# A change to a kernel

A Trainium2 kernel in raw Bass. Each change is traced through the code before it is run; then its result is given, and at the end why.

## The inputs

From the reference program:

~~~python
D_MODEL = 1024
BATCH = 1
SEQ = 512
DEPTH = 2
MLA_HEADS = 6
MLA_Q_RANK = 384
MLA_KV_RANK = 256
MLA_NOPE = 64
MLA_ROPE = 32
MLA_QK = MLA_NOPE + MLA_ROPE
MLA_V = 64
DIFF_HEADS = 4
DIFF_QK = 64
DIFF_V = 2 * DIFF_QK
GQA_HEADS = 6
GQA_KV_HEADS = 2
GQA_GROUP = GQA_HEADS // GQA_KV_HEADS
GQA_DIM = 64
GRID_W = 64
Q_BLOCK = 128
ROPE_THETA = 10000.0
EPS = 1e-6
FFN_HIDDEN = -(-(8 * D_MODEL) // (3 * 256)) * 256
IN_SIZES = [
    MLA_Q_RANK, MLA_KV_RANK, MLA_ROPE,
    DIFF_HEADS * 2 * DIFF_QK, DIFF_HEADS * 2 * DIFF_QK, DIFF_HEADS * DIFF_V,
    GQA_HEADS * GQA_DIM, GQA_KV_HEADS * GQA_DIM, GQA_KV_HEADS * GQA_DIM,
]
IN_WIDTH = sum(IN_SIZES)
IN_OFFSETS = [int(v) for v in np.cumsum(IN_SIZES)[:-1]]
MIX_WIDTH = MLA_HEADS * MLA_V + DIFF_HEADS * DIFF_V + GQA_HEADS * GQA_DIM
DEPTH_2 = 1
CTX_LEN = 256
CHUNK = 64
GLA_HEADS = 4
GLA_DK = D_MODEL // 2
GLA_DV = D_MODEL
GLA_DK_HEAD = GLA_DK // GLA_HEADS
GLA_DV_HEAD = GLA_DV // GLA_HEADS
GLA_RANK = 16
def setup_inputs(seed=0):
    out = dict(first_inputs(seed))
    for name, value in second_inputs(seed + 1).items():
        if name != "x":
            out[name + "_2"] = value
    return out
def setup_inputs(seed=0):
    import zlib
    import numpy as np
    out = dict(_drawn_inputs(seed))
    spreads = {}
    factors = {'mla_q_norm': 8.0,
     'mla_kv_norm': 5.486,
     'mla_q_gain': 8.0,
     'mla_k_gain': 8.0,
     'gqa_q_gain': 8.0,
     'gqa_k_gain': 8.0,
     'mlstm_conv_w_2': 7.554,
     'mlstm_conv_b_2': 8.0,
     'mlstm_norm_g_2': 3.428}
    for name, (base, spread) in spreads.items():
        noise = np.random.default_rng([zlib.crc32(name.encode()), seed]).standard_normal(out[name].shape)
        drawn = base * np.exp(spread * noise) if base else spread * noise
        out[name] = jnp.asarray(drawn.astype(out[name].dtype))
    for name, factor in factors.items():
        out[name] = (out[name] * factor).astype(out[name].dtype)
    return out
~~~

## The kernel

This version passes the check below. Parts that the changes do not touch are left out, as marked.

~~~python
import numpy as np
from contextlib import ExitStack
import concourse.bass as bass
from concourse import mybir
F32 = mybir.dt.float32
ALU = mybir.AluOpType
ACT = mybir.ActivationFunctionType
AX = mybir.AxisListType
D, S, L, P = 1024, 512, 2, 128
KT, TT = D // P, S // P
EPS = 1e-6
AH, AR, AC, AN, AQK, AV = 6, 384, 256, 64, 96, 64
RD = AQK - AN
BH, BD, BV = 4, 64, 128
GH, GK, GD = 6, 2, 64
IN_W = AR + AC + RD + 3 * BH * BV + (GH + 2 * GK) * GD
MIX = AH * AV + BH * BV + GH * GD
# ... lines 18 to 30 left out
class Program:
    def __init__(self, engine, chain=None):
        self.e, self.chain, self.seen = engine, chain, {}
    def more(self, sem, k=1):
        self.seen[sem] = self.seen.get(sem, 0) + k
        self.e.wait_ge(sem, self.seen[sem])
    def do(self, ins, sem=None):
        sem = sem or self.chain
        ins.then_inc(sem, 1)
        self.more(sem)
    def also(self, sem):
        self.e.sem_inc(sem, 1)
    def release(self, sem):
        self.also(sem)
        self.seen[sem] = self.seen.get(sem, 0) + 1
# ... lines 46 to 57 left out
def build(nc, A, out):
    ctx = ExitStack()
    with ctx:
        def sb(name, shape, dt=F32):
            return ctx.enter_context(nc.sbuf_tensor(name, shape, dt))
# ... lines 63 to 92 left out
        rsg = sb("rsg", [P, TT])
        den = sb("den", [P, 1])
        emc = sb("emc", [P, 2, TT, NH2])
        mrow = sb("mrow", [NH2, 2, 4, 6])
        U32 = mybir.dt.uint32
        tri = C[:, 2560:2816].bitcast(U32).rearrange("p (a b) -> p a b", a=2)
        tribias = C[:, 0:256].rearrange("p (a b) -> p a b", a=2)
        pick = C[0:NH2, 256:768].rearrange("p (a b) -> p a b", a=NH2)
# ... lines 101 to 107 stand in the diff
        ssO = sb("ssO", [P, TT, BH])
        krt = sb("krt", [P, TT, RD])
        NSLOT, SLOT = 3, 4096
        with ExitStack() as mixing:
            U = mixing.enter_context(nc.sbuf_tensor("U", [P, KT, 768], F32))
            R = mixing.enter_context(nc.sbuf_tensor("R", [P, 26624], F32))
            ring = mixing.enter_context(nc.sbuf_tensor("ring", [P, NSLOT, SLOT], F32))
        with ExitStack() as parts:
# ... lines 116 to 136 left out
        raws = sb("raws", [P, 2, FP])
        wH = sb("wH", [P, 2, FP], FR)
        wL = sb("wL", [P, 2, FP], FR)
        T = R[:, 0:4608].rearrange("p (t c) -> p t c", t=TT)
        Tg = R[:, 4608:6656].rearrange("p (t c) -> p t c", t=TT)
        V = R[:, 6656:10752].rearrange("p (t c) -> p t c", t=TT)
        vtmp = R[:, 10752:11904].rearrange("p (a c) -> p a c", a=2)
        ptmp = R[:, 11904:12288].rearrange("p (a c) -> p a c", a=2)
# ... lines 145 to 152 stand in the diff
        Pb = R[:, 24576:25600].rearrange("p (a c) -> p a c", a=2)
        PTb = R[:, 25600:26624].rearrange("p (a c) -> p a c", a=2)
        TA = U[:, :, :].rearrange("p a c -> p (a c)")[:, 0:TT * 1152].rearrange("p (t c) -> p t c", t=TT)
        O = T[:, :, 0:BH * BV]
        xin = R[:, 0:TT * D].rearrange("p (t c) -> p t c", t=TT)
        cT = QK[:, 8:13, :]
        ropeT = QK[0:RD, 5, :]
        def x_high(k):
# ... lines 161 to 179 stand in the diff
        def pair_items(p_):
            i = p_ // TT
            if FAMILY[p_] == "diff":
                return [("dq%d" % i, "dk%d" % i)]
            if FAMILY[p_] == "gqa":
                return [("gq%d" % (i - BH), "gk")]
            i = 2 * (i - BH - GH // 2)
            return [("mq%d" % h, "mk%d" % h) for h in (i, i + 1)]
        def items_needed(p_):
            return max(ITEMS.index(item) for q_k in pair_items(p_) for item in q_k) + 1
        def banks_filled(p_):
            return min(p_, N_DIFF) + 2 * max(p_ - N_DIFF, 0)
        VA, VB, VG = 0, AH * AV, AH * AV + BH * BV
# ... lines 193 to 249 left out
                                          R[0:NH2, m_rows + 768:m_rows + 1536])]
        rM = [R[0:NH2, m_rows + 1536:m_rows + 2304],
              R[0:NH2, m_rows + 2304:m_rows + 3072]]
        rT = R[0:NH2, at:at + 768]
        ctxin = R[:, 14208:16256].rearrange("p (t c) -> p t c", t=CT)
        ctxT = R[:, 16256:18304].rearrange("p (k c) -> p k c", k=KT)
        U0 = U[:, :, 0:256]
        psum = [ctx.enter_context(nc.psum_tensor(f"ps{i}", [P, 512], F32)) for i in range(4)]
# ... lines 258 to 264 stand in the diff
        Tg4 = Tg[:, :, 0:GH * GD].rearrange("p t (i s c) -> p t i s c", s=GK, c=GD)
        PX = [spare[:, 0, :].rearrange("p (a c) -> p a c", a=2), spare[:, 1, :].rearrange("p (a c) -> p a c", a=2), Pb]
        PT = [PTb, SQ[:, :, 0:512]]
        ADA = [(m, 0) for m in range(16)] + [(m, 1) for m in range(16)] + [(m, 0) for m in range(16, 48)]
        ADA_FIRST, N_ADA = 5, len(ADA) // L
        const_in = sem("const_in")
        fg_in = [sem(f"fg_in{l}") for l in range(L)]
        x_in = sem("x_in")
# ... lines 273 to 293 left out
        qk_full, qk_high, qk_ready = sem("qk_full"), sem("qk_high"), sem("qk_ready")
        combined, sums_inverted, weighted = sem("combined"), sem("sums_inverted"), sem("weighted")
        pt_full, pt_act, pt_dve = sem("pt_full"), sem("pt_act"), sem("pt_dve")
        v_full, v_done, ot_full, ot_done = sem("v_full"), sem("v_done"), sem("ot_full"), sem("ot_done")
# ... lines 298 to 327 left out
        WO = [[(0, 384), (384, 768), (768, 1024)], [(0, 256), (256, 512), (512, 768), (768, 1024)]]
        HK = FT // 2
        NF = FT + 2 * KT
        FFN_W = [(A["w_gate_up"][0], A["w_down"][0]), (A["w_gate_up"][1], A["w_down"][1]),
                 (A["w_ffn_in_2"][0], A["w_ffn_out_2"][0])]
        f_by = []
        before = []
# ... lines 335 to 343 stand in the diff
                + [("gqa_q", G0, GH // 2 * GD), ("gqa_q", G0 + GH // 2 * GD, GH // 2 * GD), ("gqa_kv", G0 + GH * GD, 2 * GK * GD)]
                + quarter_pieces("latent", 0, c1)
                + quarter_pieces("diff_v", c1 + 2 * BH * BV, BH * BV))
        L_PIECES = [len(W_IN) + 2 + len(WO[l]) for l in range(L)]
        def piece_parts(i, n):
            h = SLOT // 2
            return [ring_parts[:, i, o:o + KT * n].rearrange("p (k c) -> p k c", k=KT) for o in (h, 0)]
# ... lines 351 to 375 left out
        def second_pieces():
# ... lines 377 to 391 left out
            for m in range(KT):
                yield lambda i, m=m: [
                    (slot(i, KT, P, n * KT * P), cols(src, a + m * P, a + (m + 1) * P))
                    for n, (src, a) in enumerate(((w, O_BR), (A["w_br_gla_2"][0], 0), (w, O_BR + D), (A["w_br_mlstm_2"][0], 0)))]
# ... lines 396 to 417 left out
        def rotate(vp, v, t, Tt, inv, tmp, H, d_, g, tab, ready, l, nq, axial):
            ta, tb = tmp[:, 0, :], tmp[:, 1, :]
            for j, (h0, h1) in enumerate(((0, nq), (nq, H))):
# ... lines 421 to 433 left out
        def gla_order(d):
            return list(range(12)) if d == 0 else [3, 2, 1, 0] + list(range(11, 3, -1))
# ... lines 436 to 446 left out
        def finish_act(act, ap, ab, f):
            ysb = R[:, 14208:14208 + TT * D].rearrange("p (t c) -> p t c", t=TT)
            for t in range(TT):
                for half in range(2):
                    bank = ab.take(act)
                    ap.do(f(ysb[:, t, half * 512:(half + 1) * 512], bank[:, :], ACT.Copy), a_free)
# ... lines 453 to 455 left out
        def _(pool):
# ... lines 457 to 475 left out
            def head_gains(l):
                for j, (q, dim, dst) in enumerate([("mla_q_gain", AQK, gA), ("diff_q_gain", BD, gB), ("gqa_q_gain", GD, gG)]):
# ... lines 478 to 480 left out
                for j, nm in enumerate(["diff_lq1", "diff_lk1", "diff_lq2", "diff_lk2"]):
# ... lines 482 to 489 left out
            def vectors():
                for j, c in enumerate((A["c_2"][0], A["c_ctx_2"])):
                    pool.dma_start(cvec[:, :, j], by_feature(c), allow_slow_non_contiguous=True).then_inc(c_in, 16)
            def more_vectors():
                vector(bada[:, :], by_feature(A["b_ada_2"][0]))
                for j, nm in enumerate(["norm1_g_2", "norm2_g_2", "final_g_2", "gla_norm_g_2", "mlstm_norm_g_2"]):
# ... lines 496 to 500 left out
                    vector(bdec[:, d, :], by_feature(A["gla_b_dec_2"][0, d]))
                vector(bgate[:, :], A["mlstm_b_gate_2"][0].rearrange("g h -> h g"))
            def low_part(l, j):
                n_ = W_IN[j][2]
                i = piece_landed(l, j)[0]
                high, low = piece_parts(i, n_)
                pg.more(piece_high)
# ... lines 508 to 514 stand in the diff
                o = O[:, t, :].rearrange("p (h d) -> p h d", h=BH)
                pg.do(nc.gpsimd.tensor_tensor(o, o, bc(ssO[:, t, :], BV, 2), ALU.mult))
                pg.do(nc.gpsimd.tensor_tensor(o, o, bc(gO[:, l, :], BH, 1), ALU.mult), o_ready)
            def conditioning(l):
                pool.wait_ge(cs_ready, 1)
                for a in range(l * N_ADA, (l + 1) * N_ADA):
                    w = ada_half(a)
                    pool.wait_ge(ada_in[a % 2], 16 * (a // 2 + 1))
# ... lines 523 to 528 left out
            between = [tables, lambda: head_gains(0), lambda: head_gains(1), vectors, lambda: feature_gains(1)]
            for l in range(L):
                for j in range(len(W_IN)):
                    low_part(l, j)
                    if l == 0 and j < len(between):
                        between[j]()
# ... lines 535 to 545 left out
                for p_ in range(N_DIFF, N_PAIR):
                    weigh(l, p_)
                    if p_ in OUTPUT_NORM_AT:
                        if p_ == OUTPUT_NORM_AT[0]:
                            pg.more(diff_inv_ready)
                        output_norm(l, OUTPUT_NORM_AT.index(p_))
# ... lines 552 to 566 left out
        def _(pe):
            pp = Program(pe)
            ab, db = Banks(A_BANKS, a_full, a_free), Banks(D_BANKS, d_full, d_free)
# ... lines 570 to 578 left out
            def mm(o, a, b, first, last):
                return nc.tensor.matmul(o, a, b, start=first, stop=last)
            def group(ring_, o, pairs):
                for k, (a, b) in enumerate(pairs):
                    ins = mm(o, a, b, k == 0, k == len(pairs) - 1)
                return ins
            def transposes(views, rows_):
                bank = ab.fill(pe)
                for t, v in enumerate(views):
# ... lines 588 to 604 left out
            def spread_roots(n):
                bank = db.fill(pe)
                pp.more(diag_ready)
                mm(bank[:, 0:n], ones[:, :], dg[:, 0:n], True, True).then_inc(d_full, 1)
# ... lines 609 to 624 left out
            def part_transposes(l, item, released):
                nonlocal item_at
                n = ITEMS.index(item)
                bank, h = ITEM_BANK[n], int(item[-1]) if item != "gk" else GH // 2
                pe.wait_ge(*released)
                for t in range(TT):
                    if item[0] == "m":
                        at_ = h * AQK + (AH * AQK if item[1] == "k" else 0)
                        v_ = TA[:, t, at_:at_ + AQK]
                    elif item[0] == "d":
                        v_ = T[:, t, (512 if item[1] == "k" else 0) + h * P:][:, 0:P]
                    else:
                        v_ = Tg[:, t, h * P:(h + 1) * P]
                    ins = nc.tensor.transpose(bank[0:item_rows(item), t * P:(t + 1) * P], v_, ident[:, :])
                ins.then_inc(qk_full, 1)
                item_at += 1
                assert item_at == l * len(ITEMS) + n + 1
            def attend(l):
                done = l * len(ITEMS)
# ... lines 644 to 650 stand in the diff
                        if item == "gk":
                            pe.wait_ge(gT_ready, (l + 1) * TT)
                        if item == "mq0":
                            pe.wait_ge(aT_ready, (l + 1) * TT)
                        bank = id(ITEM_BANK[n])
                        part_transposes(l, item, released[bank])
                        released[bank] = (qk_ready, done + n + 1)
                def scores(p_):
                    a, t = first + p_, p_ % TT
                    if a >= 2:
                        pe.wait_ge(s_exp, a - 1)
                    pe.wait_ge(qk_ready, done + items_needed(p_))
                    q_k, o, tok = pair_items(p_), SP[a % 2], slice(t * P, (t + 1) * P)
                    if len(q_k) == 1:
                        (qh, ql), (kh, kl) = [ITEM_SLOTS[item] for item in q_k[0]]
                        for n, (q, k) in enumerate(((qh, kh), (qh, kl), (ql, kh))):
# ... lines 667 to 669 left out
                    else:
                        for c in range(2):
                            (qh, ql), (kh, kl) = [ITEM_SLOTS[item] for item in q_k[c]]
                            for n, (q, k) in enumerate(((qh, kh), (qh, kl), (ql, kh))):
                                ins = mm(o[:, c, :], QKP[0:AQK, q, tok], QKP[0:AQK, k, :], n == 0, n == 2)
                    ins.then_inc(s_full, 1)
                def probabilities(p_):
                    a = first + p_
                    if FAMILY[p_] == "diff":
                        pe.wait_ge(combined, l * N_DIFF + p_ + 1)
                    else:
                        pe.wait_ge(weighted, l * (N_PAIR - N_DIFF) + p_ - N_DIFF + 1)
                    for c in range(1 if FAMILY[p_] == "diff" else 2):
                        bank = A_BANKS[c]
                        pe.wait_ge(*released[id(bank)])
                        for s_ in range(TT):
                            ins = nc.tensor.transpose(bank[:, s_ * P:(s_ + 1) * P], PX[a % 3][:, c, s_ * P:(s_ + 1) * P], ident[:, :])
                        ins.then_inc(pt_full, 1)
                        released[id(bank)] = (pt_act, a + 1) if c == 0 else (pt_dve, l * (N_PAIR - N_DIFF) + p_ - N_DIFF + 1)
                def values(p_):
                    a, i, t = first + p_, p_ // TT, p_ % TT
# ... lines 691 to 697 stand in the diff
                        released[id(bank)] = (v_done, v0 + p_ + 1)
                        return
                    n = (p_ - N_DIFF) // TT
                    bank = D_BANKS[0]
                    pe.wait_ge(pt_dve, l * (N_PAIR - N_DIFF) + p_ - N_DIFF + 1)
                    if t == 0:
                        pe.wait_ge(*released[id(bank)])
                    for s_ in range(TT):
                        for c in range(2):
                            at_ = VG + c * GD if FAMILY[p_] == "gqa" else VA + (2 * (i - BH - GH // 2) + c) * AV
                            ins = mm(bank[c * AV:(c + 1) * AV, t * P:(t + 1) * P], V[:, s_, at_:at_ + AV],
                                     pt[:, c, s_ * P:(s_ + 1) * P], s_ == 0, s_ == TT - 1)
                    if t == TT - 1:
                        ins.then_inc(ot_full, 1)
                        released[id(bank)] = (ot_done, ot0 + n + 1)
                def diff_outputs(f):
                    bank = D_BANKS[1]
                    pe.wait_ge(*released[id(bank)])
                    if f == 0:
                        pe.wait_ge(o_ready, (l + 1) * TT)
                    for t in range(TT):
# ... lines 719 to 734 stand in the diff
                for bank in (*A_BANKS, D_BANKS[1]):
                    pe.wait_ge(*released[id(bank)])
                assert db.n % 2 == 1
            X = lambda k: xn[:, k, :]
            def layer(l):
                if l == 0:
                    norm_sums(X, TT, range(KT))
                spread_roots(S)
                unseen = KT
                for what, a, n in W_IN:
                    i = weights()
                    pp.more(piece_low)
                    high, low = piece_parts(i, n)
# ... lines 748 to 757 left out
                    def by_token(c, width):
                        for t in range(TT):
                            three(ab.fill(pe)[:, 0:width],
                                  lambda k: [x(k)[:, t * P:(t + 1) * P] for x in (x_high, x_low)],
                                  lambda k: [p_[:, k, c:c + width] for p_ in (high, low)])
                    if what == "latent":
                        for m in range(n // P):
                            three(ab.fill(pe)[:, :], lambda k: [p_[:, k, m * P:(m + 1) * P] for p_ in (high, low)],
                                  lambda k: [x_high(k), x_low(k)])
                        if n % P:
                            m = n // P * P
                            three(ab.fill(pe)[0:RD, :], lambda k: [p_[:, k, m:m + RD] for p_ in (high, low)],
# ... lines 770 to 775 left out
                        square_sum(0, 3, lambda k: QK[:, k, :], csq_ready)
                        square_sum(3, 5, lambda k: QK[:, k, :], csq_ready)
                        pe.wait_ge(a_free, rope_taken)
                        bank = ab.fill(pe)
                        for t in range(TT):
                            ins = nc.tensor.transpose(bank[:, t * RD:(t + 1) * RD], ropeT[:, t * P:(t + 1) * P], ident[0:RD, 0:RD])
                        ins.then_inc(a_full, 1)
                    if what == "diff_v" and a == V_AT:
# ... lines 784 to 789 stand in the diff
                    tokens(lambda k: cT[:, k, :], 3, slot(i, 3, 576), half * 288, 288)
                read_by.append((a_full, ab.n))
                i = weights()
                for half in range(2):
                    tokens(lambda k: cT[:, 3 + k, :], 2, slot(i, 2, 768), half * 384, 384)
                read_by.append((a_full, ab.n))
                attend(l)
                sums = None
                for a, e in WO[l]:
                    i = weights(3)
                    w = slot(i, 10, e - a)
                    for m in range((e - a) // P):
                        bank = db.fill(pe)
                        for n, k in enumerate(MIX_ORDER):
# ... lines 804 to 813 left out
            def ffn(l, sums):
# ... lines 815 to 818 left out
                def products(o, w, act_h, act_l, ks, first, last, on_tile=None):
                    for k in ks:
# ... lines 821 to 823 left out
                        mm(o, wh(k), act_h(k), first and k == ks[0], False)
# ... lines 825 to 886 left out
            def projections(gates_first=False):
# ... lines 888 to 892 left out
                def steps(name, m=0):
# ... lines 894 to 911 left out
                    for k, (a_, b_) in enumerate(pairs):
# ... lines 913 to 921 left out
            def some(steps, n):
                for _ in range(n):
                    next(steps, None)
# ... lines 925 to 935 left out
            def gla_scan(h, d, nxt):
                _, _, v_, _ = head(h)
                pp.more(qk_decayed)
                bank = db.fill(pe)
                for j in range(TT):
                    ins = mm(bank[:, j * P:(j + 1) * P], ki[:, d, j * P:(j + 1) * P], qd[:, d, j * P:(j + 1) * P], True, True)
                ins.then_inc(d_full, 1)
                key_transposes(kd[:, d, :])
                transposed = ab.n
# ... lines 945 to 954 stand in the diff
                pp.more(st_ready)
                for j in range(TT):
                    bank = db.fill(pe)
                    mm(bank[:, 0:DV], SC[:, d, j, :], v_[:, CT + j, 0:DV], True, False)
                    for half in range(2):
                        s_ = gla_order(d).index(4 + 2 * j + half)
                        ins = mm(bank[half * CH:(half + 1) * CH, 0:DV], qd[:, d, j * P + half * CH:j * P + (half + 1) * CH],
# ... lines 962 to 970 left out
            first = projections()
            for name, m in PROJECTIONS:
                run(first(name, m))
# ... lines 974 to 1015 left out
            def mlstm_scan(h, d, nxt):
# ... lines 1017 to 1024 left out
                between = nxt("v", (1, 4)[d])
                job(db, lambda b: b[:, :], [(sel, rWK[d][:, 256:768])])
                some(between, 3)
# ... lines 1028 to 1030 left out
                some(between, 2)
                job(db, lambda b: b[:, :], [(sel, rWI[d][:, :])])
                run(between)
# ... lines 1034 to 1043 left out
                between = nxt("v", 3) if d == 0 else nxt("gate", 0)
                for t in mlstm_order(d)[:-1]:
                    job(db, lambda b: b[:, 0:DV + 1], [(kdtm[:, t, :], v_[:, t, :])])
                    some(between, 2)
                pp.more(sc_ready)
                pp.more(st_ready)
                for j in range(TT):
                    s_ = mlstm_order(d).index(CT + j)
# ... lines 1052 to 1147 left out
        def _(act):
            ap = Program(act, act_step)
            ab = Banks(A_BANKS, a_full, a_free)
            f = nc.scalar.activation
            for k in range(KT):
                bank = ab.take(act)
                ap.do(f(xT[:, k, :], bank[:, :], ACT.Copy), a_free)
# ... lines 1155 to 1161 left out
            def root(nt=TT):
                bank = ab.take(act)
                ap.do(f(rt[:, 0:nt], bank[:, 0:nt], ACT.Sqrt, bias=eps[:, :], scale=1.0 / D), a_free)
# ... lines 1165 to 1172 left out
            def copy_out(dst, src, sem=None):
                ap.do(f(dst, src, ACT.Copy), sem)
            def high(l, item):
                n = ITEMS.index(item)
                act.wait_ge(qk_full, l * len(ITEMS) + n + 1)
                r = item_rows(item)
                ap.do(f(QKP[0:r, ITEM_SLOTS[item][0], :], ITEM_BANK[n][0:r, :], ACT.Copy), qk_high)
            def attend(l):
                first, pt0 = l * N_PAIR, l * banks_filled(N_PAIR)
                def exponentials(p_):
                    a = first + p_
                    act.wait_ge(s_max, a + 1)
# ... lines 1185 to 1216 stand in the diff
                if l == 0:
                    for k in range(KT):
                        square(k)
                root()
                pieces = iter(range(len(W_IN)))
                def split_next():
                    j = next(pieces, None)
                    if j is not None:
                        (i, landed), n = piece_landed(l, j), W_IN[j][2]
                        act.wait_ge(w_in[i], landed)
                        ap.do(f(piece_parts(i, n)[0], slot(i, KT, n), ACT.Copy), piece_high)
                split_next()
                for k in range(KT):
                    ap.more(scaled)
                    ap.do(f(x_high(k), Pb[:, k % 2, :], ACT.Copy), high_ready)
# ... lines 1232 to 1254 left out
                ap.do(f(rs[:, :, :], ss[:, :, :], ACT.Sqrt, bias=eps[:, :], scale=1.0 / BD))
                ap.do(f(rsG[:, :, :], ssG[:, :, :], ACT.Sqrt, bias=eps[:, :], scale=1.0 / GD), rt_ready)
# ... lines 1257 to 1264 left out
                for j, n in ((0, AR), (1, AC)):
                    bank = ab.take(act)
                    ap.do(f(PTb[:, j, :], bank[:, :], ACT.Sqrt, bias=eps[:, :], scale=1.0 / n), a_free)
# ... lines 1268 to 1270 left out
                for c in (0, 256):
# ... lines 1272 to 1274 left out
                        if t == 1:
                            split_next()
                    if c == 0:
                        for item in BESIDE[-2]:
                            high(l, item)
                if l == 0:
                    act.wait_ge(c_in, 32)
                    ap.do(f(cvec[:, :, :], cvec[:, :, :], ACT.Silu), cs_ready)
# ... lines 1283 to 1288 stand in the diff
                        copy_out(TA[:, t, half * 288:(half + 1) * 288], bank[:, 0:288], a_free)
                        head_squares(TA[:, t, half * 288:(half + 1) * 288], 288)
                for half in range(2):
                    for t in range(TT):
                        bank = ab.take(act)
                        b = bank[:, 0:384].rearrange("p (h c) -> p h c", h=3)
                        tk = TA[:, t, 576 + half * 288:576 + (half + 1) * 288].rearrange("p (h c) -> p h c", h=3)
                        copy_out(tk[:, :, 0:AN], b[:, :, 0:AN])
# ... lines 1297 to 1300 left out
                ap.do(f(rsA[:, :, :], ss[:, :, 0:12], ACT.Sqrt, bias=eps[:, :], scale=1.0 / AQK), rt_ready)
                attend(l)
                ffn_silu(l)
            def ffn_silu(l):
# ... lines 1305 to 1307 left out
                def split_high(q):
# ... lines 1309 to 1313 left out
                    ap.do(f(wH[:, g % 2, 0:n], raws[:, g % 2, 0:n], ACT.Copy), wh_ready)
                split_high(0)
                for k in range(KT):
                    ap.more(scaled)
                    ap.do(f(xH[:, k, :], Pb[:, k % 2, :], ACT.Copy), high_ready)
                split_high(1)
                for q in range(NF):
# ... lines 1321 to 1330 left out
                    if ada_at(l, q) is not None:
                        m, c = ADA[ada_at(l, q)]
                        ap.more(ada_full)
                        ap.do(f(mod[:, m, c:c + 1], SP[1][:, 1, 0:1], ACT.Copy), ada_read)
# ... lines 1335 to 1339 left out
            for kp in range(4):
                bank = ab.take(act)
                ap.do(f(ctxT[:, 2 * kp:2 * kp + 2, :], bank[:, :].rearrange("p (k c) -> p k c", k=2), ACT.Copy), a_free)
# ... lines 1343 to 1349 left out
            def evacuate(h, *jobs):
                q_, k_, v_, g_ = head(h)
                mlstm = h >= NH2
                for name, m in jobs:
# ... lines 1354 to 1367 left out
                    elif name == "q":
                        ap.do(f(q_, bank[:, :], ACT.Copy, scale=float(DK) ** -0.5), a_free)
# ... lines 1370 to 1372 left out
            def decay_exponents(h, d, beside=()):
# ... lines 1374 to 1379 left out
                ap.do(f(W2, W2, ACT.Exp, scale=-1.0))
                ap.do(f(W2, W2, ACT.Ln, bias=ones[:, 0:1]), ln_ready)
                ap.more(b_ready)
                ap.do(f(W4, W3[:, 256:768], ACT.Exp, scale=1.0 / 16), eq_ready)
                ap.do(f(W5, W3[:, 256:768], ACT.Exp, scale=-1.0 / 16), ek_ready)
                last = W3.rearrange("p (c l) -> p c l", l=CH)[:, :, CH - 1 if d == 0 else 0]
                ap.do(f(dec[:, d, :], last, ACT.Exp, scale=1.0 / 16), dec_ready)
                evacuate(h + 1, *beside)
                ap.more(b2_ready)
                ap.do(f(W2, W1, ACT.Exp, scale=1.0 / 16), ekd_ready)
# ... lines 1390 to 1393 left out
            def head_norm(scratch):
# ... lines 1395 to 1397 left out
                ap.do(f(rsg[:, :], ssg[:, :], ACT.Sqrt, bias=eps[:, :], scale=1.0 / DV), og_root)
# ... lines 1399 to 1423 left out
            ap.do(f(LT, LT, ACT.Exp, scale=-1.0))
# ... lines 1425 to 1431 left out
            for d in range(2):
# ... lines 1433 to 1436 left out
                ap.do(f(rM[d], rM[d], ACT.Exp, scale=-1.0), rows_exp)
# ... lines 1438 to 1441 left out
            for h in range(NH2):
                def beside(*jobs):
                    if h + 1 < NH2:
                        evacuate(NH2 + h + 1, *jobs)
                if h > 0:
                    beside(("q", 0), ("k", 0), ("k", 1))
                beside(("v", 0))
                for d in range(2):
                    if d == 0:
                        bank = ab.take(act)
                        ap.do(f(KQ, bank[:, :].rearrange("p (a c) -> p a c", a=TT), ACT.Copy, scale=float(DK) ** -0.5), a_free)
                        ap.also(kq_ready)
                    beside(("v", (1, 4)[d]))
# ... lines 1455 to 1457 left out
                    beside(*((("v", 2), ("v", 3)), (("v", 5), ("gate", 0)))[d])
                head_norm(mlstm_squares)
                beside(("gate", 1))
# ... lines 1461 to 1472 left out
        def _(dve):
            vp = Program(dve, dve_step)
            db = Banks(D_BANKS, d_full, d_free)
# ... lines 1476 to 1494 left out
            def spread(nt=TT):
                vp.more(root_ready)
                vp.do(v.reciprocal(rt[:, 0:nt], rt[:, 0:nt]))
                vp.do(v.tensor_tensor(dg[:, 0:nt * P].rearrange("p (a b) -> p a b", a=nt), bc(ident[:, :], nt, 1),
# ... lines 1499 to 1517 left out
            def low(l, item):
                n = ITEMS.index(item)
                r, (hi, lo) = item_rows(item), ITEM_SLOTS[item]
                dve.wait_ge(qk_high, l * len(ITEMS) + n + 1)
                vp.do(v.tensor_tensor(QKP[0:r, lo, :], ITEM_BANK[n][0:r, :], QKP[0:r, hi, :].bitcast(F32), ALU.subtract), qk_ready)
            def attend(l):
                first, pt0 = l * N_PAIR, l * banks_filled(N_PAIR)
# ... lines 1525 to 1535 stand in the diff
                        vp.do(v.tensor_scalar(ratio[:, 0:1], rsum[:, n:n + 1], rinv[:, n + 1:n + 2], lams[:, l, 0:1], ALU.mult, ALU.mult))
                        px = PX[a % 3]
                        vp.do(v.scalar_tensor_tensor(px[:, 0, :], px[:, 1, :], ratio[:, 0:1], px[:, 0, :], ALU.mult, ALU.add), combined)
                def transposed(p_):
                    dve.wait_ge(pt_full, pt0 + banks_filled(p_) + 2)
                    vp.do(v.tensor_copy(PT[(first + p_) % 2][:, 1, :], A_BANKS[1][:, :]), pt_dve)
                def head_pair(p_):
                    n = (p_ - N_DIFF) // TT
                    dve.wait_ge(ot_full, l * (N_PAIR - N_DIFF) // TT + n + 1)
                    vp.do(v.tensor_copy(mixT[(7, 8, 9, 0, 1, 2)[n]], D_BANKS[0][:, :]), ot_done)
                def output_squares(t):
                    if t == 0:
                        dve.wait_ge(v_done, (l + 1) * N_DIFF)
# ... lines 1549 to 1568 stand in the diff
                            vp.also(ss_ready)
                    if p_ == OUTPUT_ROOT_AT + 1:
                        vp.more(rt_ready)
                        vp.do(v.reciprocal(ssO[:, :, :], ssO[:, :, :]), diff_inv_ready)
            def layer(l):
                dve.wait_ge(fg_in[l], 64)
                norm_into_parts(first_gain(l, 0), None, x_low, x_high)
                for j in range(4):
# ... lines 1577 to 1588 left out
                vp.do(v.reciprocal(rsG[:, :, :], rsG[:, :, :]), gqa_inv_ready)
                for t in range(TT):
                    rotate(vp, v, t, T, rs, vtmp, 16, BD, gB, ropeB, bT_ready, l, 8, False)
                vp.more(root_ready, 2)
                vp.do(v.reciprocal(PTb[:, 0, :], PTb[:, 0, :]))
                vp.do(v.reciprocal(PTb[:, 1, :], PTb[:, 1, :]))
                for k in range(5):
                    vp.do(v.scalar_tensor_tensor(cT[:, k, :], cT[:, k, :], fg[:, l, 16 + k:17 + k], PTb[:, k // 3, :],
# ... lines 1597 to 1603 stand in the diff
                        sums(ss[:, t, j * 3:(j + 1) * 3], (3, AQK))
                vp.also(ss_ready)
                vp.more(rt_ready)
                vp.do(v.reciprocal(rsA[:, :, :], rsA[:, :, :]), inv_ready)
                attend(l)
                for m in range(KT):
                    bank = db.take(dve)
                    vp.do(v.tensor_tensor(xT[:, m, :], xT[:, m, :], bank[:, :], ALU.add), d_free)
# ... lines 1612 to 1615 left out
            def norm_into_parts(gain, shift, x_l, x_h, beside=None):
                inv = spread()
                if beside:
                    beside()
                def low(k):
                    vp.more(high_ready)
                    vp.do(v.tensor_tensor(x_l(k), Pb[:, k % 2, :], x_h(k).bitcast(F32), ALU.subtract), xn_ready)
                for k in range(KT):
# ... lines 1624 to 1628 left out
                    if k >= 1:
                        low(k - 1)
                low(KT - 1)
# ... lines 1632 to 1636 left out
            def split(high, low, value, sem):
                vp.do(v.tensor_copy(high, value))
                vp.do(v.tensor_tensor(low, value, high.bitcast(F32), ALU.subtract), sem)
# ... lines 1640 to 1668 left out
            for j, (g, sc, c) in enumerate(((0, sc1, 0), (0, sc1, 1), (1, sc2, 0))):
# ... lines 1670 to 1696 left out
            def states(order, st, width, scale):
                for s_, c in enumerate(order[:-1]):
# ... lines 1699 to 1701 left out
                    else:
                        vp.do(v.scalar_tensor_tensor(st[:, s_ + 1, 0:width], st[:, s_, 0:width], scale(c), bank[:, 0:width],
                                                     ALU.mult, ALU.add), d_free)
                vp.also(st_ready)
            def gla_outputs(h, d):
# ... lines 1707 to 1709 left out
                states(gla_order(d), ST, DV, lambda c: dec[:, d, c:c + 1])
# ... lines 1711 to 1795 left out
            def mlstm_outputs(h, d):
                q_, k_, _, _ = head(h)
                scale = float(DK) ** -0.5
# ... lines 1799 to 1801 left out
                vp.do(v.scalar_tensor_tensor(kdm[:, 256:768], k_[:, 256:768], scale, bank[:, :], ALU.mult, ALU.mult), d_free)
                bank = db.take(dve)
                vp.do(v.tensor_copy(dec[:, d, 0:6], bank[:, 256:262]))
                vp.do(v.scalar_tensor_tensor(kdm[:, 0:256], k_[:, 0:256], scale, bank[:, 0:256], ALU.mult, ALU.mult), d_free)
# ... lines 1806 to 1894 left out
~~~

## The check

Each version is built for the chip and then run in the instruction-level simulator with its race detector on. The run must end, and the outputs must be finite and agree with the reference within bounds. A version can fail by a data race, a semaphore race, a deadlock, NaN or inf, wrong values, a read of memory that it has not written, or a refusal by the build. The simulator fills memory that was never written with NaN and refuses most reads of bytes that still belong to an earlier tile. The race detector takes semaphore waits and drains, with what follows from them, as order. Queue order serves between TensorE's matmuls and transposes, except in the row-tile case below; on another engine it does not order a compute instruction's write after an earlier compute instruction's read, whatever the distance. It also counts as data races, when nothing orders them, two engines on one PSUM bank and 32-partition quadrant, reads included; two matmuls from different row tiles of one tiling mode into one bank and quadrant; and two Pool instructions in which different Q7 cores both read or both write the same 16 partitions, the cores being counted from each operand's start partition. A wait on an engine's compute instruction covers its earlier compute instructions. Most reads of SBUF or PSUM bytes last written under another tensor's name are refused, padding included.

## Change 1, to the kernel above

~~~diff
--- before.py
+++ after.py
@@ -101,7 +101,6 @@
         seg = C[:, 768:1536]
         wup = C[0:2 * RANK, 1536:2560].rearrange("p (a b) -> p a b", a=2)
         rt = sb("rt", [P, TT])
-        rsum = sb("rsum", [P, 8])
         ss = sb("ss", [P, TT, 16])
         rs = sb("rs", [P, TT, 16])
         rsA = sb("rsA", [P, TT, 12])
@@ -145,8 +144,9 @@
         ssG = R[:, 12672:12704].rearrange("p (t c) -> p t c", t=TT)
         rsG = R[:, 12704:12736].rearrange("p (t c) -> p t c", t=TT)
         ratio = R[:, 12736:12738]
-        nmax = R[:, 12800:12808]
-        rinv = R[:, 12808:12816]
+        nmax = R[:, 12800:12816]
+        rinv = R[:, 12816:12832]
+        rsum = R[:, 12832:12848]
         gtmp = R[:, 11904:12672].rearrange("p (a c) -> p a c", a=2)
         SQ = R[:, 13056:14208].rearrange("p (a c) -> p a c", a=2)
         QK = R[:, QK_AT:QK_AT + 20 * S].rearrange("p (a c) -> p a c", a=20)
@@ -161,19 +161,19 @@
             return UP[:, k, 256:768]
         def x_low(k):
             return x_lows[:, k, :] if k < KT - 1 else x_low_last[:, :]
-        MIX_SLOTS = (0, 1, 2, 9, 10, 11, 12)
+        MIX_SLOTS = (0, 1, 2, 4, 5, 6, 7)
         mixT = [QK[:, a, :] for a in MIX_SLOTS] + [R[:, 4608 + i * S:4608 + (i + 1) * S] for i in range(3)]
         N_DIFF, N_PAIR = BH * TT, (BH + GH // 2 + AH // 2) * TT
         FAMILY = ["diff"] * N_DIFF + ["gqa"] * (GH // 2 * TT) + ["mla"] * (AH // 2 * TT)
-        BESIDE = {-2: ["dq0", "dk0"], -1: ["dq1"], 0: ["dk1"], 3: ["dq2"], 4: ["dk2"], 7: ["dq3"], 8: ["dk3"],
-                  10: ["gk"], 11: ["gq0"], 12: ["gq1"], 13: ["gq2"],
-                  18: ["mq0"], 20: ["mk0"], 22: ["mq1"], 24: ["mk1"],
-                  26: ["mq2", "mk2"], 27: ["mq3"], 28: ["mk3"], 30: ["mq4", "mk4"], 31: ["mq5"], 32: ["mk5"]}
+        BESIDE = {-2: ["dq0", "dk0"], -1: ["dq1", "dk1"], 2: ["dq2"], 3: ["dk2"], 6: ["dq3"], 7: ["dk3"],
+                  9: ["gk"], 10: ["gq0"], 12: ["gq1"], 13: ["gq2"],
+                  17: ["mq0"], 19: ["mk0"], 21: ["mq1"], 23: ["mk1"],
+                  24: ["mq2"], 25: ["mk2"], 26: ["mq3"], 27: ["mk3"], 28: ["mq4"], 29: ["mk4"], 30: ["mq5"], 31: ["mk5"]}
         ITEMS = [item for p_ in sorted(BESIDE) for item in BESIDE[p_]]
         ITEM_SLOTS = {"gk": (2, 3), "gq0": (9, 10), "gq1": (11, 12), "gq2": (0, 1)}
         for h, four in enumerate(((0, 1, 2, 3), (4, 5, 6, 7), (13, 14, 15, 16), (17, 18, 19, 8))):
             ITEM_SLOTS["dq%d" % h], ITEM_SLOTS["dk%d" % h] = four[0:2], four[2:4]
-        for h, four in enumerate(((4, 5, 6, 7), (13, 14, 15, 16), (17, 18, 19, 8), (0, 1, 2, 3), (4, 5, 6, 7), (13, 14, 15, 16))):
+        for h, four in enumerate(((4, 5, 6, 7), (13, 14, 15, 16), (17, 18, 19, 8), (0, 1, 2, 3), (9, 10, 11, 12), (13, 14, 15, 16))):
             ITEM_SLOTS["mq%d" % h], ITEM_SLOTS["mk%d" % h] = four[0:2], four[2:4]
         def item_rows(item):
             return AQK if item[0] == "m" else P
@@ -258,7 +258,8 @@
         SP = [ctx.enter_context(nc.psum_tensor(f"scores{i}", [P, 2, 512], F32)) for i in range(2)]
         A_BANKS, D_BANKS = psum[0:2], psum[2:4]
         A_BANKS_2 = A_BANKS + [SP[0][:, 0, :]]
-        ITEM_BANK = [D_BANKS[0], D_BANKS[1]] + [A_BANKS[1] if item[0] in "dg" else D_BANKS[1] for item in ITEMS[2:]]
+        ITEM_BANK = ([D_BANKS[0], D_BANKS[1]] * 2 + [A_BANKS[1], D_BANKS[1]] * 4
+                     + [D_BANKS[1] for item in ITEMS if item[0] == "m"])
         def ada_half(a):
             return spare[:, a % 2, :]
         dg = PTb[:, 0, :]
@@ -335,9 +336,9 @@
         def quarter_pieces(what, a, n):
             return [(what, a + o, min(256, n - o)) for o in range(0, n, 256)]
         V_AT = c1 + 2 * BH * BV
-        OUTPUT_NORM_AT = (26, 28, 30, 32)
-        OUTPUT_SQUARES_AT, OUTPUT_ROOT_AT = (18, 19, 20, 21), 22
-        DIFF_OUTPUTS_AT = (34, 35, 36, 37)
+        OUTPUT_NORM_AT = (28, 30, 32, 34)
+        OUTPUT_SQUARES_AT, OUTPUT_ROOT_AT = (21, 22, 23, 24), 26
+        DIFF_OUTPUTS_AT = (36, 37, 38, 39)
         MIX_ORDER = (3, 4, 5, 6, 7, 8, 9, 0, 1, 2)
         G0 = c1 + 3 * BH * BV
         W_IN = (quarter_pieces("diff_qk", c1, 2 * BH * BV)
@@ -508,7 +509,7 @@
                 pg.do(nc.gpsimd.tensor_tensor(low, slot(i, KT, n_), high.bitcast(F32), ALU.subtract), piece_low)
             def weigh(l, p_):
                 a = l * N_PAIR + p_
-                r = 2 * (a % 4)
+                r = 2 * (a % 8)
                 pg.more(sums_inverted)
                 pg.do(nc.gpsimd.tensor_tensor(PX[a % 3], PX[a % 3], bc(rinv[:, r:r + 2], S, 2), ALU.mult), weighted)
             def output_norm(l, t):
@@ -644,7 +645,7 @@
                 first = l * N_PAIR
                 pt0, v0, ot0 = l * banks_filled(N_PAIR), l * N_DIFF, l * (N_PAIR - N_DIFF) // TT
                 released = {id(A_BANKS[0]): (a_free, ab.n), id(A_BANKS[1]): (a_free, ab.n),
-                            id(D_BANKS[0]): (qk_ready, done + 1), id(D_BANKS[1]): (qk_ready, done + 2)}
+                            id(D_BANKS[0]): (qk_ready, done + 3), id(D_BANKS[1]): (qk_ready, done + 4)}
                 def beside(p_):
                     for item in BESIDE.get(p_, ()):
                         n = ITEMS.index(item)
@@ -691,7 +692,7 @@
                     pt = PT[a % 2]
                     pe.wait_ge(pt_act, a + 1)
                     if FAMILY[p_] == "diff":
-                        bank = D_BANKS[p_ % 2]
+                        bank = D_BANKS[0]
                         pe.wait_ge(*released[id(bank)])
                         group(None, bank[:, 0:BV], [(pt[:, 0, s_ * P:(s_ + 1) * P], V[:, s_, VB + i * BV:VB + (i + 1) * BV])
                                                     for s_ in range(TT)]).then_inc(v_full, 1)
@@ -719,16 +720,15 @@
                         ins = nc.tensor.transpose(bank[:, t * P:(t + 1) * P], O[:, t, f * P:(f + 1) * P], ident[:, :])
                     ins.then_inc(mix_full, 1)
                     released[id(bank)] = (mix_done, l * BH + f + 1)
-                beside(-1)
                 scores(0)
                 scores(1)
-                for p_ in range(N_PAIR + 2):
+                for p_ in range(N_PAIR + 4):
                     if p_ + 2 < N_PAIR:
                         scores(p_ + 2)
-                    if 1 <= p_ <= N_PAIR:
-                        probabilities(p_ - 1)
-                    if p_ >= 2:
-                        values(p_ - 2)
+                    if 2 <= p_ < N_PAIR + 2:
+                        probabilities(p_ - 2)
+                    if p_ >= 4:
+                        values(p_ - 4)
                     beside(p_)
                     if p_ in DIFF_OUTPUTS_AT:
                         diff_outputs(DIFF_OUTPUTS_AT.index(p_))
@@ -784,6 +784,8 @@
                         pp.more(bT_ready, TT)
                         for item in BESIDE[-2]:
                             part_transposes(l, item, (d_free, db.n))
+                for n, item in enumerate(BESIDE[-1]):
+                    part_transposes(l, item, (qk_ready, l * len(ITEMS) + n + 1))
                 pp.more(c_ready, 5)
                 i = weights()
                 for half in range(2):
@@ -945,10 +947,12 @@
                 run(nxt("v", (2, 5)[d]))
                 pe.wait_ge(a_free, transposed)
                 between = nxt("v", 3) if d == 0 else nxt("gate", 0)
-                for c in gla_order(d)[:-1]:
+                order = gla_order(d)[:-1]
+                for c in order:
                     b_, t = c % 2 * CH, c // 2
                     job(db, lambda b: b[:, 0:DV], [(kdt[b_:b_ + CH, t, :], v_[b_:b_ + CH, t, 0:DV])])
-                    some(between, 1)
+                    if order.index(c) % 2:
+                        some(between, 2)
                 if d == 0:
                     run(nxt("v", 4))
                 pp.more(sc_ready)
@@ -1185,32 +1189,31 @@
                     if p_ >= 3:
                         act.wait_ge(pt_full, pt0 + banks_filled(p_ - 2))
                     for c in range(2):
-                        n = 2 * (a % 4) + c
+                        n = 2 * (a % 8) + c
                         ap.do(f(PX[a % 3][:, c, :], SP[a % 2][:, c, :], ACT.Exp, bias=nmax[:, n:n + 1], accum_out=rsum[:, n:n + 1]),
                               s_exp if c == 1 else None)
                 def transposed(p_):
                     act.wait_ge(pt_full, pt0 + banks_filled(p_) + 1)
                     ap.do(f(PT[(first + p_) % 2][:, 0, :], A_BANKS[0][:, :], ACT.Copy), pt_act)
                 def diff_output(p_):
-                    h, t, r = p_ // TT, p_ % TT, 2 * ((first + p_) % 4)
+                    h, t, r = p_ // TT, p_ % TT, 2 * ((first + p_) % 8)
                     act.wait_ge(v_full, l * N_DIFF + p_ + 1)
-                    ap.do(f(O[:, t, h * BV:(h + 1) * BV], D_BANKS[p_ % 2][:, 0:BV], ACT.Copy, scale=rinv[:, r:r + 1]), v_done)
-                for item in BESIDE[-1]:
-                    high(l, item)
-                for p_ in range(N_PAIR + 2):
+                    ap.do(f(O[:, t, h * BV:(h + 1) * BV], D_BANKS[0][:, 0:BV], ACT.Copy, scale=rinv[:, r:r + 1]), v_done)
+                for p_ in range(N_PAIR + 5):
+                    if p_ >= 1:
+                        for item in BESIDE.get(p_ - 1, ()):
+                            high(l, item)
                     if p_ < N_PAIR:
                         exponentials(p_)
-                    if 1 <= p_ <= N_PAIR:
-                        transposed(p_ - 1)
-                    if 2 <= p_ < N_DIFF + 2:
-                        diff_output(p_ - 2)
-                    for item in BESIDE.get(p_, ()):
-                        high(l, item)
+                    if 3 <= p_ < N_PAIR + 3:
+                        transposed(p_ - 3)
+                    if 5 <= p_ < N_DIFF + 5:
+                        diff_output(p_ - 5)
                     if p_ == OUTPUT_ROOT_AT:
                         ap.more(ss_ready)
                         ap.do(f(ssO[:, :, :], ssO[:, :, :], ACT.Sqrt, bias=eps[:, :], scale=1.0 / BV), rt_ready)
-                    if p_ in DIFF_OUTPUTS_AT:
-                        i = DIFF_OUTPUTS_AT.index(p_)
+                    if p_ - 1 in DIFF_OUTPUTS_AT:
+                        i = DIFF_OUTPUTS_AT.index(p_ - 1)
                         act.wait_ge(mix_full, l * BH + i + 1)
                         ap.do(f(mixT[3 + i], D_BANKS[1][:, :], ACT.Copy), mix_done)
             def layer(l):
@@ -1283,6 +1286,8 @@
                 if l == 0:
                     act.wait_ge(lam_dot, L)
                     ap.do(f(lams[:, :, 2:4], lams[:, :, 0:2], ACT.Exp), lam_exp)
+                for item in BESIDE[-1]:
+                    high(l, item)
                 for half in range(2):
                     for t in range(TT):
                         bank = ab.take(act)
@@ -1525,11 +1530,11 @@
                 def rowmax(p_):
                     a = first + p_
                     dve.wait_ge(s_full, a + 1)
-                    n = 2 * (a % 4)
+                    n = 2 * (a % 8)
                     vp.do(v.tensor_reduce(nmax[:, n:n + 2], SP[a % 2][:, :, :], AX.X, ALU.max, negate=True), s_max)
                 def inverses(p_):
                     a = first + p_
-                    n = 2 * (a % 4)
+                    n = 2 * (a % 8)
                     dve.wait_ge(s_exp, a + 1)
                     vp.do(v.reciprocal(rinv[:, n:n + 2], rsum[:, n:n + 2]), None if p_ < N_DIFF else sums_inverted)
                     if p_ < N_DIFF:
@@ -1549,20 +1554,19 @@
                     o = O[:, t, :]
                     vp.do(v.tensor_tensor(vtmp[:, 0, 0:512], o, o, ALU.mult))
                     vp.do(v.tensor_reduce(ssO[:, t, :], vtmp[:, 0, 0:512].rearrange("p (h d) -> p h d", h=BH), AX.X, ALU.add))
-                for item in BESIDE[-1]:
-                    low(l, item)
                 rowmax(0)
-                for p_ in range(N_PAIR + 2):
+                for p_ in range(N_PAIR + 5):
                     if p_ + 1 < N_PAIR:
                         rowmax(p_ + 1)
-                    if p_ < N_PAIR:
-                        inverses(p_)
-                    if N_DIFF < p_ <= N_PAIR:
-                        transposed(p_ - 1)
-                    if p_ - 2 >= N_DIFF and (p_ - 2) % TT == TT - 1:
-                        head_pair(p_ - 2)
-                    for item in BESIDE.get(p_, ()):
-                        low(l, item)
+                    if 1 <= p_ <= N_PAIR:
+                        inverses(p_ - 1)
+                    if N_DIFF + 3 <= p_ < N_PAIR + 3:
+                        transposed(p_ - 3)
+                    if p_ - 5 >= N_DIFF and (p_ - 5) % TT == TT - 1:
+                        head_pair(p_ - 5)
+                    if p_ >= 1:
+                        for item in BESIDE.get(p_ - 1, ()):
+                            low(l, item)
                     if p_ in OUTPUT_SQUARES_AT:
                         output_squares(OUTPUT_SQUARES_AT.index(p_))
                         if p_ == OUTPUT_SQUARES_AT[-1]:
@@ -1597,7 +1601,7 @@
                                                  ALU.mult, ALU.mult), c_ready)
                 if l == 0:
                     set_lambda()
-                for item in BESIDE[-2]:
+                for item in BESIDE[-2] + BESIDE[-1]:
                     low(l, item)
                 for j in range(4):
                     for t in range(TT):
~~~

### Trace

1. Hunks, in order.
- `rsum` moves from its own tensor into `R[:, 12832:12848]`. `nmax` and `rinv` grow to 16 columns.
- `MIX_SLOTS`, `BESIDE`, the mq4/mk4 slots (now 9 to 12) and `ITEM_BANK` change.
- The output-norm, squares, root and diff-output trips move later.
- The statistic slots go from `a % 4` to `a % 8` on Pool, ACT and DVE.
- Diff values use `D_BANKS[0]` only. The initial `released` entries become `done + 3` and `done + 4`.
- The PE loop issues `probabilities(p_ - 2)` and `values(p_ - 4)`.
- Items of `BESIDE[-1]` are transposed before the MLA token products. Their `high` and `low` calls move to match.
- `gla_scan` interleaves two steps after every second job.
- The ACT and DVE loops run 45 trips, with `transposed(p_ - 3)`, `diff_output(p_ - 5)`, `head_pair(p_ - 5)` and the items of trip p-1.

2. Space and overlap in `R`: `ratio` ends at 12738, `nmax` covers 12800-12816, `rinv` 12816-12832, `rsum` 12832-12848, and `SQ` starts at 13056. The printed views do not overlap. `accum_out` writes `rsum` under `R` before `v.reciprocal` reads it. Whether an omitted line still names the old `rsum` cannot be seen.

3. Item counts: `BESIDE` holds 2+2+4 diff, 4 GQA and 12 MLA items, which is 24. `ITEM_BANK` has 4 + 8 + 12 = 24 entries. The length fits.

4. Early items: dq1 goes to D0 after `(qk_ready, l*24 + 1)` and dk1 to D1 after `l*24 + 2`. Can this lock? PE waits for DVE `low(dq0)`, which needs `high(dq0)`, placed earlier on ACT. DVE `low(dq1)` needs `qk_high`, and ACT `high(dq1)` needs `qk_full` from PE, which issues it before `pp.more(c_ready, 5)`. There is no cycle. Slots 4 to 7 include `ropeT` at slot 5; PE read it before issuing the item, and `qk_full` covers that read. Slots 8 to 12 (`cT`) stay untouched. D0 is later taken by `values(0)` after `done + 3`, the item dq1.

5. Loop progress: an item of trip q has its `low` in DVE trip q+1, and `scores(p)` is in PE trip p-2, so q must be at most p-3. dk2 at 3 serves pair 8; dk3 at 7 serves 12; gq0 at 10 serves 16; gq2 at 13 serves 24; mk1 at 23 serves 28; mk3 at 27 serves 32; mk5 at 31 serves 36. ACT trip p needs PE trip p-1, and PE trip p needs ACT trip p for `s_exp`. Deadlock is not found.

6. Slot reuse in QK: an item in PE trip q follows `scores(q + 2)`. mq3 on slots 0, 1 at trip 26 follows `scores(28)`, and gq2 is last read by pair 27. mk3 at 27 replaces gk, last read by 27. mq5 at 30 follows `scores(32)`, and mq1 ends at 31. mq4 on 9, 10 replaces gq0, ended at 19. Diff outputs into slots 4 to 7 from trip 36 follow mq0/mk0, ended at 31. `head_pair` n=3 writes slot 0 in DVE trip 36, after `ot_full` from PE trip 35; mq3 was last read by `scores(35)` in trip 33. These close on `qk_full`, `mix_full` and `ot_full`.

7. Statistics modulo 8: `inverses(a)` waits `s_exp, a + 1`, raised in ACT trip p. The old reader `diff_output(a - 8)` ran in ACT trip p-3, so it is covered. `rsum` reuse by `exp(a)` waits `s_max, a + 1`, which covers the earlier `inverses(a - 8)` on DVE. `nmax` reuse waits `s_full`, which follows `s_exp` of older pairs.

8. PX has three buffers. `exp(p)` waits `pt_full` for pair p-3, and the transposes that read PX come before that increment. Ordered.

9. PT has two buffers: `PT = [PTb, SQ[:, :, 0:512]]`. Does `transposed(p)` wait for `values(p - 2)`, which reads the same buffer? Its only wait is `act.wait_ge(pt_full, pt0 + banks_filled(p_) + 1)`. In the old PE loop trip k issued `probabilities(k - 1)`, then `values(k - 2)`; thus `values(p - 2)` sat in trip p, before `probabilities(p)` in trip p+1, and `pt_full` covered it. In the new loop, trip k issues `probabilities(k - 2)` and then `values(k - 4)`. Both `probabilities(p)` and `values(p - 2)` fall in trip p+2, with the values after the increment.

10. By hand, l=0, p=2. PE trip 4: `scores(6)`; `probabilities(2)` raises `pt_full` to 3; `values(0)` has matmuls reading `PT[0][:, 0, ...]` = PTb. ACT trip 5: `BESIDE` has no key 4, so no `high`. `exponentials(5)` waits `s_max` 6 (from `scores(5)`, PE trip 3) and `pt_full` at `banks_filled(3)` = 3. `transposed(2)` then waits `pt_full` at 0+2+1 = 3 and writes `PT[0][:, 0, :]`. Nothing there waits for `values(0)`.

11. Is there an indirect order? `diff_output(0)` waits `v_full` 1, but comes after `transposed(2)` in the same ACT trip. DVE's `rowmax(5)` depends on PE trip 3, and the items of trip 3 precede PE trip 4. In the other direction, `values(0)` waits only `pt_act` 1 and `qk_ready` 3, both met earlier. Thus the ACT write and the PE reads are unordered. The pattern repeats on each trip whose PE part carries no item; from pair 18 on, DVE `transposed` has the same exposure on half 1.

12. PSUM: A0 is refilled after `pt_act`; A1 holds items 4, 6, 8, 10 until `qk_ready`, then pairs from 16. D0 in the diff phase is refilled after `v_done`, and its first MLA/GQA use waits for the last `v_done`. D1 carries items and then diff outputs. No conflict is found. In `gla_scan` the step total is 11 before and 10 after; whether the remaining steps are drained rests partly on omitted lines.

13. Weighing: banks, statistic slots, QK slots and progress hold. The double-buffered PT does not, since its reader moved behind the only increment that the writer waits for. The detector takes semaphore waits as order and not timing, so the first overlap, `values(0)` against ACT `transposed(2)` on PTb in layer 0, should be reported as a write after an unordered read. The forecast is a data race.

Verdict before the run: it fails with a data race (chance of passing: 4 in 100).

### Result

The version failed with a data race.

~~~text
RaceCondition: Single-core race (core 0)
WRITE(R) without proper synchronization with prior op READ(R) which is PE instruction #1201, but this WRITE is only synchronized with PE instructions through #1200.
Prior Instruction I-2662 :  PE Matmult wait:S[qk_ready]>=3 out=[dt.float32@ps2_set:[[512, 128], [1, 128]]] in=[dt.float32@R_set+7040:[[26624, 128], [1, 128]], dt.float32@R_set+25600:[[26624, 128], [1, 128]]] start_tensor_calc=True stop_tensor_calc=False tile_size=(128, 128) tile_position=(0, 0) 
Current Instruction I-15299 : ACT Activation wait:S[pt_full]>=3 out=[dt.float32@R_set+25600:[[26624, 128], [1, 512]]] in=[dt.float32@ps0_set:[[512, 128], [1, 512]], 0, 1, 0] func=ActivationFunctionType.Copy  update:S[pt_act]++1
~~~

## Trying a fix

Steps 9 and 10 found it. PE #1201 (I-2662) is the first matmul of `values(0)`, reading `R` at 25600, `PTb`. I-15299 is ACT `transposed(2)`, whose `pt_full` 3 covers PE only through #1200. The repair must place `values(p - 2)` before that increment.

~~~diff
--- before.py
+++ after.py
@@ -726,8 +726,8 @@
                     if p_ + 2 < N_PAIR:
                         scores(p_ + 2)
+                    if p_ >= 4:
+                        values(p_ - 4)
                     if 2 <= p_ < N_PAIR + 2:
                         probabilities(p_ - 2)
-                    if p_ >= 4:
-                        values(p_ - 4)
                     beside(p_)
                     if p_ in DIFF_OUTPUTS_AT:
~~~

In trip p+2 `values(p - 2)` now precedes `probabilities(p)`, so both `pt_full` increments cover its reads, for ACT and DVE alike. The new risk is deadlock: values wait for `qk_ready`, `pt_act`, `pt_dve`, `v_done` or `ot_done`, but those come from work that needs PE only through the previous trip. The two calls use different PSUM banks. A second hidden fault, perhaps in left-out lines or in `gla_scan` with its ten steps, remains possible but less likely than a pass. Chance of passing: 84 in 100.

The patched version passed the check.

The pass confirms that no race or deadlock remains for the check in the patched version, which was not run on a chip. The patch cures the fault: the reads now come before the increments that ACT and DVE wait for. The later trips of the change stay. What it gives up is that `probabilities(p_ - 2)` could be issued ahead of the waits inside `values(p_ - 4)`. The try's "must" is too strict: an increment raised by the last matmul of `values(p - 2)`, which ACT's and DVE's `transposed(p)` wait for, would also order the writes after the reads.

## Why change 1 failed

The deciding rule is the check's: a wait on an engine's compute instruction covers its earlier compute instructions, not later ones. Before the change `values(p - 2)` ran in PE trip p and `probabilities(p)` in trip p+1, so ACT's and DVE's `pt_full` waits covered the reads. The Trainium skill's architecture overview calls unsynchronized access to the same memory by parallel engines a real hazard; a chip could overwrite probabilities while PE streams them.

The trace in hindsight. The forecast was right, by the real cause: step 9 found the lost order and step 10 named the exact pair that the message prints. Both hold.

Step 11's exposure of DVE's half from pair 18 on was not reported separately. The patched version does not have it, since `values(16)` now precedes both increments for pair 18.

The patched version differs from the failing one only in this order. Its pass therefore settles for the check the doubts about the unseen `rsum` lines (step 2) and the `gla_scan` drain (step 12), both of which rested on left-out lines. It also agrees with what steps 4 to 8 conclude on progress, slots and statistics.

To carry over. When a software pipeline's stages are shifted, recheck the writer of each double buffer that another engine reads: a wait of its own, or a chain of waits that it follows, must rest on an increment that comes no earlier than that engine's last read of the buffer, and this holds within one loop trip too.
